# A change to a kernel

A Trainium2 kernel in Tile for eight cores. Each change is traced through the code before it is run; then its result is given, and at the end why.

## The inputs

From the reference program:

~~~python
D_MODEL = 1024
BATCH = 1
SEQ = 1024
DEPTH = 2
HEAD_DIM = 64
SWA_HEADS = 8
SWA_KV_HEADS = 2
SWA_WINDOW = 128
SWA_BLOCK = SWA_WINDOW
RWKV_HEADS = 8
RWKV_DIM = RWKV_HEADS * HEAD_DIM
RWKV_W_LORA = 64
RWKV_A_LORA = 64
RWKV_G_LORA = 128
RWKV_GN_EPS = 64e-5
NSA_HEADS = 16
NSA_KV_HEADS = 4
CMP_LEN = 32
CMP_STRIDE = 16
CMP_HIDDEN = 256
SEL_LEN = 64
N_SEL = 8
NSA_WINDOW = 256
NSA_QBLOCK = 64
N_BRANCH = 3
D_FF = 2816
CONV_WIDTH = 3
NORM_EPS = 1e-6
N_EVEN = (DEPTH + 1) // 2
N_ODD = DEPTH // 2
SWA_Q_COLS = SWA_HEADS * HEAD_DIM
SWA_KV_COLS = SWA_KV_HEADS * HEAD_DIM
SWA_COLS = SWA_Q_COLS + 2 * SWA_KV_COLS
RWKV_SPLITS = (RWKV_DIM, RWKV_DIM, RWKV_DIM, RWKV_W_LORA, RWKV_A_LORA, RWKV_G_LORA)
RWKV_COLS = sum(RWKV_SPLITS)
HY_COLS = SWA_COLS + RWKV_COLS
HY_OUT = SWA_Q_COLS + RWKV_DIM
NSA_KV_COLS = NSA_KV_HEADS * HEAD_DIM
NSA_SPLITS = (NSA_HEADS * HEAD_DIM,) + (NSA_KV_COLS,) * 6 + (NSA_HEADS * N_BRANCH,)
NSA_COLS = sum(NSA_SPLITS)
~~~

The reference program's inputs, by name, type and shape, before any split over the cores:

~~~text
x: bfloat16 [1, 1024, 1024]
mix_pre_g: bfloat16 [2, 1024]
mix_post_g: bfloat16 [2, 1024]
ffn_pre_g: bfloat16 [2, 1024]
ffn_post_g: bfloat16 [2, 1024]
hy_w_in: bfloat16 [1, 1024, 2560]
hy_w_out: bfloat16 [1, 1024, 1024]
swa_sinks: bfloat16 [1, 8]
rwkv_mu: bfloat16 [1, 1792]
rwkv_w0: bfloat16 [1, 512]
rwkv_w2: bfloat16 [1, 64, 512]
rwkv_a0: bfloat16 [1, 512]
rwkv_a2: bfloat16 [1, 64, 512]
rwkv_g2: bfloat16 [1, 128, 512]
rwkv_k_k: bfloat16 [1, 512]
rwkv_k_a: bfloat16 [1, 512]
rwkv_r_k: bfloat16 [1, 8, 64]
rwkv_ln_g: bfloat16 [1, 512]
rwkv_ln_b: bfloat16 [1, 512]
nsa_w_in: bfloat16 [1, 1024, 2608]
nsa_w_out: bfloat16 [1, 1024, 1024]
nsa_cmp_pos_k: bfloat16 [1, 32, 64]
nsa_cmp_w1_k: bfloat16 [1, 32, 64, 256]
nsa_cmp_w2_k: bfloat16 [1, 256, 64]
nsa_cmp_pos_v: bfloat16 [1, 32, 64]
nsa_cmp_w1_v: bfloat16 [1, 32, 64, 256]
nsa_cmp_w2_v: bfloat16 [1, 256, 64]
ffn_w_up: bfloat16 [2, 1024, 5632]
ffn_conv_w: bfloat16 [2, 3, 2816]
ffn_conv_b: bfloat16 [2, 2816]
ffn_w_down: bfloat16 [2, 2816, 1024]
~~~

## The kernel

This version passes the check below. Parts that the changes do not touch are left out, as marked.

~~~python
import numpy as np
import ml_dtypes
from concourse import mybir
import concourse.bass as bass
from concourse.kernels.custom_comms import mesh
BF = mybir.dt.bfloat16
F32 = mybir.dt.float32
I32 = mybir.dt.int32
ACT = mybir.ActivationFunctionType
ALU = mybir.AluOpType
AX = mybir.AxisListType.X
GROUPS = [list(range(8))]
ds = bass.ds
NEG = -1e30
SELV = 3e38
def input_shard_spec():
    return {"x": (None, ("core_a", "core_b", "hbm"), None)}
def _bf(a):
    return np.asarray(a, np.float32).astype(ml_dtypes.bfloat16)
def _tables():
    t = {}
    t["ident"] = _bf(np.eye(128))
# ... lines 23 to 39 left out
    t["mlow"] = _bf(np.tile((same & (s > u)).astype(np.float32), (1, 4)))
    sc = np.ones((128, 512), np.float32)
# ... lines 42 to 122 left out
def kernel(tc, ins, outs):
    nc = tc.nc
    V, S, G, PE, SY = nc.vector, nc.scalar, nc.gpsimd, nc.tensor, nc.sync
# ... lines 126 to 128 left out
    par = ppe % 2
    with tc.sbuf_pool(name="st", bufs=1) as st, tc.sbuf_pool(name="w1", bufs=1) as wp, \
            tc.sbuf_pool(name="tmp", bufs=2) as tp, \
            tc.psum_pool(name="pb", bufs=4) as pb, tc.psum_pool(name="pd", bufs=2) as pd:
        def PB(shape, dt=F32):
            return pb.tile(shape, dt, tag="b", name="psb")
        def PD(shape, dt=F32):
            return pd.tile(shape, dt, tag="d", name="psd")
        def load_const(n, dt, pre=None, parts=None):
            a = tabs[n]
            src = a[:, :] if pre is None else a[ds(pre, 1)].rearrange("o p f -> p (o f)")
            t = st.tile([src.shape[0], src.shape[1]], dt, name="c_" + n)
            SY.dma_start(out=t[:], in_=src)
            return t
        def mm(out, l, r, a=True, z=True):
            return PE.matmul(out, l, r, start=a, stop=z)
        x = st.tile([128, 1024], F32, name="xres")
        xb = tp.tile([128, 1024], BF, name="xb", tag="b2k", bufs=4)
        SY.dma_start(out=xb[:], in_=ins["x"][0])
        def row_bc(ap, n, name, pool=tp, tag=None):
            t = pool.tile([128, n], BF, name=name, tag=tag or name)
            SY.dma_start(out=t[:], in_=ap.to_broadcast([128, n]) if False else ap.partition_broadcast(128))
            return t
        def grow(nm, l):
            return row_bc(ins[nm][l], 1024, "grow", wp, tag="gpre" if "pre" in nm else "gpost")
        g_mix_pre = grow("mix_pre_g", 0)
        ident = load_const("ident", BF)
        w_in = wp.tile([128, 8, 652], BF, tag="w_up", name="w_in")
        hw = ins["hy_w_in"][0].rearrange("(n p) c -> p n c", p=128)
        g4 = pid // 4
        for o, src in ((0, 768 + pid * 64), (64, 1280 + pid * 64), (128, 640 + g4 * 64), (192, 1792 + pid * 64),
                       (256, pid * 64), (320, 512 + g4 * 64)):
            SY.dma_start(out=w_in[:, :, o:o + 64], in_=hw[:, :, ds(src, 64)])
        SY.dma_start(out=w_in[:, :, 384:640], in_=hw[:, :, 2304:2560])
        NCOL = 24
        cb16 = st.tile([128, NCOL], BF, name="cb16")
        V.memset(cb16[:], 0.0)
        def col(c, p0, src, n):
            SY.dma_start(out=cb16[p0:p0 + n, c:c + 1], in_=src.rearrange("(p o) -> p o", o=1))
        mu = ins["rwkv_mu"][0]
# ... lines 169 to 179 left out
        SY.dma_start(out=cb16[:, 9:10], in_=ins["swa_sinks"][0][ds(pid, 1)].partition_broadcast(128))
        cols = st.tile([128, NCOL], F32, name="cols")
        V.tensor_copy(cols[:], cb16[:])
        omu = st.tile([128, 4], F32, name="omu")
        V.tensor_scalar(out=omu[:], in0=cols[:, 0:4], scalar1=-1.0, scalar2=1.0, op0=ALU.mult, op1=ALU.add)
        half = st.tile([128, 2], F32, name="half")
        V.tensor_scalar(out=half[:], in0=cols[:, 4:6], scalar1=0.5, scalar2=None, op0=ALU.mult)
        oka = st.tile([128, 1], F32, name="oka")
        V.tensor_scalar(out=oka[:], in0=cols[:, 7:8], scalar1=-1.0, scalar2=1.0, op0=ALU.mult, op1=ALU.add)
        sink = cols[:, 9:10]
        w2a = st.tile([128, 64], BF, name="w2a")
        SY.dma_start(out=w2a[0:64, :], in_=ins["rwkv_w2"][0][:, ds(pid * 64, 64)])
        SY.dma_start(out=w2a[64:128, :], in_=ins["rwkv_a2"][0][:, ds(pid * 64, 64)])
        g2 = st.tile([128, 64], BF, name="g2")
        SY.dma_start(out=g2[:], in_=ins["rwkv_g2"][0][:, ds(pid * 64, 64)])
# ... lines 195 to 203 left out
        def sync_after(inst, dep):
            tc.add_manual_dep(inst.ins, dep.ins.name,
                              mybir.DependencyInfo(mybir.DependencyClass.Sync, mybir.DependencyReason.DATA),
                              reason="bulk load order")
        def load_wout(src, split, deps=None):
            t = wp.tile([128, 8, 1024], BF, tag="w_out", name="w_out")
            if split:
                for e in range(2):
                    SY.dma_start(out=t[64 * e:64 * e + 64, :, :],
                                 in_=src[512 * e:512 * e + 512, :].rearrange("(n p) c -> p n c", p=64))
            else:
                d = SY.dma_start(out=t[:], in_=src.rearrange("(n p) c -> p n c", p=128))
                if deps is not None:
                    deps.append(d)
            return t
        def load_dn(l, i, deps=None):
            dn = ins["ffn_w_down"][l].rearrange("(r q) c -> q r c", r=8)
            n = 128 if i < 2 else 96
            t = wp.tile([128, 8, 1024], BF, tag="w_out" if i == 2 else "w_dn%d" % i, name="w_dn%d" % i)
            d = SY.dma_start(out=t[0:n], in_=dn[128 * i:128 * i + n])
            if deps is not None:
                deps.append(d)
            return t
        def load_ffn(l, deps=None):
            d = {}
            wd = [load_dn(l, 0, deps), load_dn(l, 1, deps)]
            up = ins["ffn_w_up"][l].rearrange("(n p) c -> p n c", p=128)
            wu = wp.tile([128, 8, 704], BF, tag="w_up", name="w_up")
            SY.dma_start(out=wu[:, :, 0:352], in_=up[:, :, ds(pid * 352, 352)])
            SY.dma_start(out=wu[:, :, 352:704], in_=up[:, :, ds(2816 + pid * 352, 352)])
            cv16 = wp.tile([128, 3, 4], BF, tag="cv16", name="cv16")
            cv = wp.tile([128, 3, 4], F32, tag="cv", name="cv")
            V.memset(cv16[:], 0.0)
            for i in range(3):
                n = 128 if i < 2 else 96
                SY.dma_start(out=cv16[0:n, i, 0:3],
                             in_=ins["ffn_conv_w"][l][:, ds(pid * 352 + 128 * i, n)].rearrange("j p -> p j"))
                SY.dma_start(out=cv16[0:n, i, 3:4],
                             in_=ins["ffn_conv_b"][l][ds(pid * 352 + 128 * i, n)].rearrange("(p o) -> p o", o=1))
            V.tensor_copy(cv[:], cv16[:])
            wd.append(load_dn(l, 2, None))
            d.update(wu=wu, cv=cv, wd=wd, post=lambda: grow("ffn_post_g", l))
            return d
        g_mix_post = grow("mix_post_g", 0)
        w_out = load_wout(ins["hy_w_out"][0], True)
        ffn = load_ffn(0)
        V.tensor_copy(x[:], xb[:])
        ss0 = st.tile([128, 2], F32, name="ss0")
        def rsqrt(v, n):
            ti = tp.tile([128, 8], I32, name="rs_i")
            y = tp.tile([128, 3, 8], F32, name="rs_y")
            a = tp.tile([128, 2, 8], F32, name="rs_a")
            V.tensor_scalar(out=ti[:, :n], in0=v.bitcast(I32), scalar1=1, scalar2=None, op0=ALU.logical_shift_right)
            V.tensor_scalar(out=y[:, 0, :n].bitcast(I32), in0=ti[:, :n], scalar1=-1.0, scalar2=1597463007.0,
                            op0=ALU.mult, op1=ALU.add)
            for m, c in enumerate((3.0, 12.0)):
                V.tensor_tensor(out=a[:, 0, :n], in0=y[:, m, :n], in1=y[:, m, :n], op=ALU.mult)
                V.tensor_tensor(out=a[:, 1, :n], in0=a[:, 0, :n], in1=v, op=ALU.mult)
                V.scalar_tensor_tensor(out=y[:, m + 1, :n], in0=a[:, 1, :n], scalar=c, in1=y[:, m, :n],
                                       op0=ALU.subtract, op1=ALU.mult)
            return y[:, 2, :n]
        def rsqrt1(ss):
            v = tp.tile([128, 1], F32, name="q_v")
            h = tp.tile([128, 1], F32, name="q_h")
            V.tensor_scalar(out=h[:], in0=ss[:, 0:1], scalar1=0.25, scalar2=256e-6, op0=ALU.mult, op1=ALU.add)
            V.scalar_tensor_tensor(out=v[:], in0=ss[:, 1:2], scalar=0.25, in1=h[:], op0=ALU.mult, op1=ALU.add)
            ti = tp.tile([128, 1], I32, name="q_i")
            y = tp.tile([128, 3], F32, name="q_y")
            a = tp.tile([128, 2], F32, name="q_a")
            V.tensor_scalar(out=ti[:], in0=v[:].bitcast(I32), scalar1=1, scalar2=None, op0=ALU.logical_shift_right)
            V.tensor_scalar(out=y[:, 0:1].bitcast(I32), in0=ti[:], scalar1=-1.0, scalar2=1597463007.0,
                            op0=ALU.mult, op1=ALU.add)
            for n, c in enumerate((3.0, 12.0)):
                V.scalar_tensor_tensor(out=a[:, n:n + 1], in0=y[:, n:n + 1], scalar=v[:], in1=y[:, n:n + 1],
                                       op0=ALU.mult, op1=ALU.mult)
                V.scalar_tensor_tensor(out=y[:, n + 1:n + 2], in0=a[:, n:n + 1], scalar=c, in1=y[:, n:n + 1],
                                       op0=ALU.subtract, op1=ALU.mult)
            return y[:, 2:3]
        def halves(ss, src, ns=(0, 1)):
            for n in ns:
                junk = tp.tile([128, 512], BF, name="junk")
                S.activation(junk[:], src(n), ACT.Square, accum_out=ss[:, n:n + 1])
        def H(t, n):
            return t[:, 512 * n:512 * n + 512]
        def gather_h(g, ss=None):
            if ss is None:
                ss = tp.tile([128, 2], F32, name="ss")
                halves(ss, lambda n: H(x, n))
            xg = tp.tile([128, 1024], BF, name="xg", tag="b2k", bufs=4)
            r = rsqrt1(ss)
            V.tensor_tensor(out=H(xg, 0), in0=H(x, 0), in1=H(g, 0), op=ALU.mult)
            G.tensor_tensor(out=H(xg, 1), in0=H(x, 1), in1=H(g, 1), op=ALU.mult)
            dg = tp.tile([128, 128], BF, name="dg")
            V.tensor_scalar(out=dg[:], in0=ident[:], scalar1=r, scalar2=None, op0=ALU.mult)
            out = []
            for n in range(2):
                pt = PB([128, 4, 128])
                for k in range(4):
                    mm(pt[:, k, :], xg[:, 512 * n + 128 * k:512 * n + 128 * k + 128], dg[:])
                mine = tp.tile([128, 4, 128], BF, name="mine")
                if n == 0:
                    V.tensor_copy(mine[:], pt[:])
                else:
                    S.activation(mine[:], pt[:], ACT.Copy)
                hT = wp.tile([128, 8, 4, 128], BF, tag="hT%d" % n, name="hT%d" % n)
                mesh.tile_mesh_allgather_device(tc, hT[:], mine[:], "R p k t -> S p R k t", replica_groups=GROUPS)
                out.append(hT)
            return out
        def post_add(pm, g, want=True):
            ss = tp.tile([128, 2], F32, name="ss")
            mg = tp.tile([128, 1024], F32, name="mg", tag="f4k")
            halves(ss, lambda n: pm[:, n, :])
            for n in range(2):
                V.tensor_tensor(out=H(mg, n), in0=pm[:, n, :], in1=H(g, n), op=ALU.mult)
            r = rsqrt1(ss)
            s2 = tp.tile([128, 2], F32, name="ss") if want else None
            for n in range(2):
                V.scalar_tensor_tensor(out=H(x, n), in0=H(mg, n), scalar=r, in1=H(x, n), op0=ALU.mult, op1=ALU.add)
                if want:
                    halves(s2, lambda _: H(x, n), (n,))
            return s2
        def fl(t):
            return t[:].rearrange("p a b -> p (a b)")
        def proj(ps, w, c0, m, hT, part=None):
            for kh in ((0, 1) if part is None else (part,)):
                for hf in range(2):
                    for k in range(4):
                        mm(ps[0:m, hf, :], w[:, 4 * kh + k, c0:c0 + m], hT[kh][:, 4 * hf:4 * hf + 4, k, :],
                           kh + k == 0, kh == 1 and k == 3)
        def proj2(w, hT, c0, c1, m=128):
            ps = [PD([128, 2, 512]), PD([128, 2, 512])]
            for part in range(2):
                for p_, c in zip(ps, (c0, c1)):
                    proj(p_, w, c, m, hT, part)
            return ps
        def layer0(hT):
            with tc.sbuf_pool(name="l0", bufs=1) as L, tc.sbuf_pool(name="l0t", bufs=2) as lt:
                TAGS = dict(thw="u1", Lx="u1", Apa="u1", tha="u2", Apb="u2", ld="u3", ATa="u3", Lc="u4", ATb="u4",
                            lo="u5", Xa="u5", vT="u6", Xb="u6")
                def T(shape, name, dt=BF):
                    return L.tile(shape, dt, name=name, tag=TAGS.get(name, name))
                ps, ps_lo = proj2(w_in, hT, 0, 384)
                t1 = tp.tile([128, 1024], F32, name="t1", tag="f4k")
                S.activation(t1[:], fl(ps), ACT.Copy, scale=omu[:, 0:1])
                r = T([128, 512], "r")
                k = T([128, 512], "k")
                for dst, a in ((r, 0), (k, 64)):
                    V.scalar_tensor_tensor(out=dst[0:64, 1:512], in0=fl(ps)[a:a + 64, 0:511], scalar=cols[a:a + 64, 0:1],
                                           in1=t1[a:a + 64, 1:512], op0=ALU.mult, op1=ALU.add)
# ... lines 353 to 356 left out
                def shifted(c0, ci, name, ps=None):
                    if ps is None:
                        ps = PD([128, 2, 512])
                        proj(ps, w_in, c0, 128, hT)
                    t1 = tp.tile([128, 1024], F32, name="t1", tag="f4k")
                    S.activation(t1[:], fl(ps), ACT.Copy, scale=omu[:, ci:ci + 1])
                    o = T([128, 1024], name)
                    V.scalar_tensor_tensor(out=o[:, 1:1024], in0=fl(ps)[:, 0:1023], scalar=cols[:, ci:ci + 1],
                                           in1=t1[:, 1:1024], op0=ALU.mult, op1=ALU.add)
                    V.tensor_copy(o[:, 0:1], t1[:, 0:1])
                    return o
# ... lines 368 to 386 left out
                EP = T([128, 512], "EP")
                S.activation(EP[:], Lc[:], ACT.Exp)
                EN = T([128, 512], "EN")
                S.activation(EN[:], Lc[:], ACT.Exp, scale=-1.0)
                EX = T([128, 512], "EX")
                S.activation(EX[:], Lx[:], ACT.Exp)
                EC = T([128, 8], "EC", F32)
# ... lines 394 to 422 left out
                AR = T([128, 4, 2, 128], "AR")
# ... lines 424 to 449 left out
                AM = T([128, 8, 512], "AM")
                Ap = [T([128, 8, 128], "Apa"), T([128, 8, 128], "Apb")]
                ApT = [T([128, 8, 128], "ATa"), T([128, 8, 128], "ATb")]
                X = [T([128, 8, 128], "Xa"), T([128, 8, 128], "Xb")]
# ... lines 454 to 514 left out
                X = X[xi]
                MT = T([64, 2, 8, 64], "MT")
# ... lines 517 to 527 left out
                RT = T([64, 8, 128], "RT")
# ... lines 529 to 554 left out
                O = T([128, 8, 128], "O")
                for h in range(2):
# ... lines 557 to 564 left out
                    mean = lt.tile([128, 4], F32, name="mean")
                    V.reduce_sum(mean[:], py[:], axis=AX)
                    V.tensor_scalar(out=mean[:], in0=mean[:], scalar1=1.0 / 64, scalar2=None, op0=ALU.mult)
                    yc = lt.tile([128, 4, 64], F32, name="yc")
                    bc = lambda a: a.rearrange("p (c o) -> p c o", o=1).to_broadcast([128, 4, 64])
                    V.tensor_tensor(out=yc[:], in0=py[:], in1=bc(mean[:]), op=ALU.subtract)
                    ysq = lt.tile([128, 4, 64], F32, name="ysq")
                    S.activation(ysq[:], yc[:], ACT.Square)
                    var = lt.tile([128, 4], F32, name="var")
# ... lines 574 to 579 left out
                    vb = lt.tile([128, 4, 64], F32, name="vb")
# ... lines 581 to 613 left out
                for a in range(2):
# ... lines 615 to 618 left out
                    PT = lt.tile([128, 8, 128], BF, name="swaPT")
# ... lines 620 to 623 left out
                    for b in range(4):
                        i = 4 * a + b
                        if i > 0:
                            mm(pO[:, i, :], PT[:, 2 * b, :], Vt[:, i - 1, 0:64], True, False)
                        mm(pO[:, i, :], PT[:, 2 * b + 1, :], Vt[:, i, 0:64], i == 0, True)
                V.tensor_tensor(out=O[:, :, 0:64], in0=pO[:],
                                in1=rec[:].rearrange("p (c o) -> p c o", o=1).to_broadcast([128, 8, 64]), op=ALU.mult)
                pt = PB([128, 8, 128], BF)
                for i in range(8):
                    PE.transpose(pt[:, i, :], O[:, i, :], ident[:])
                os_ = tp.tile([128, 8, 128], BF, name="os_", tag="b2k", bufs=4)
                V.tensor_copy(os_[:, 0:4], pt[:, 0:4])
                S.activation(os_[:, 4:8], pt[:, 4:8], ACT.Copy)
                orc = tp.tile([128, 8, 128], BF, name="orc", tag="b2k", bufs=4)
                mesh.tile_mesh_alltoall_device(tc, orc[:], os_[:], replica_groups=GROUPS)
                pm = PD([128, 2, 512])
                for n in range(2):
                    for kk in range(8):
                        mm(pm[:, n, :], orc[:, kk, :], w_out[:, kk, 512 * n:512 * n + 512], kk == 0, kk == 7)
                return post_add(pm, g_mix_post)
        def ffn_layer(f, g, ss, want=True):
            hT = gather_h(g, ss)
            wu, cv, wd = f["wu"], f["cv"], f["wd"]
            recs = []
            for i in range(3):
                m = 128 if i < 2 else 96
                if i == 0:
                    pg, pv = proj2(wu, hT, 0, 352)
                else:
                    pg = PD([128, 2, 512])
                    proj(pg, wu, 128 * i, m, hT)
                c1 = tp.tile([128, 1024], F32, name="c1", tag="f4k")
                S.activation(c1[0:m], fl(pg)[0:m], ACT.Identity, scale=cv[0:m, i, 2:3], bias=cv[0:m, i, 3:4])
                V.scalar_tensor_tensor(out=c1[0:m, 1:1024], in0=fl(pg)[0:m, 0:1023], scalar=cv[0:m, i, 1:2],
                                       in1=c1[0:m, 1:1024], op0=ALU.mult, op1=ALU.add)
                V.scalar_tensor_tensor(out=c1[0:m, 2:1024], in0=fl(pg)[0:m, 0:1022], scalar=cv[0:m, i, 0:1],
                                       in1=c1[0:m, 2:1024], op0=ALU.mult, op1=ALU.add)
                ge = tp.tile([128, 1024], BF, name="ge", tag="b2k", bufs=4)
                S.activation(ge[0:m], c1[0:m], ACT.Gelu_apprx_tanh)
                if i > 0:
                    pv = PD([128, 2, 512])
                    proj(pv, wu, 352 + 128 * i, m, hT)
                ac = tp.tile([128, 8, 128], BF, name="ac", tag="b2k", bufs=4)
                V.tensor_tensor(out=ac[0:m].rearrange("p a b -> p (a b)"), in0=fl(pv)[0:m], in1=ge[0:m], op=ALU.mult)
                rc = tp.tile([128, 8, 128], BF, name="rc", tag="rc%d" % i, bufs=1)
                mesh.tile_mesh_alltoall_device(tc, rc[0:m], ac[0:m], replica_groups=GROUPS)
                recs.append(rc)
            pm = PD([128, 2, 512])
            def dn(i, kk, n):
                m = 128 if i < 2 else 96
                return mm(pm[:, n, :], recs[i][0:m, kk, :], wd[i][0:m, kk, 512 * n:512 * n + 512],
                          i == 0 and kk == 0, i == 2 and kk == 7)
            for i in range(2):
                for kk in range(8):
                    for n in range(2):
                        dn(i, kk, n)
            for n in range(2):
                for kk in range(8):
                    last = dn(2, kk, n)
            return post_add(pm, f["post"](), want), last
        halves(ss0, lambda n: H(xb, n))
        hT = gather_h(g_mix_pre, ss0)
        ss = layer0(hT)
        ss, last = ffn_layer(ffn, grow("ffn_pre_g", 0), ss)
        g_mix_pre = grow("mix_pre_g", 1)
        nw = wp.tile([128, 8, 652], BF, tag="w_up", name="w_in")
        nsw = ins["nsa_w_in"][0].rearrange("(n p) c -> p n c", p=128)
        gq = pid // 2
        nd = SY.dma_start(out=nw[:, :, 0:256], in_=nsw[:, :, ds(gq * 256, 256)])
        sync_after(nd, last)
        for j, o in enumerate((1024, 1280, 1536, 2048, 1792, 2304)):
            SY.dma_start(out=nw[:, :, 256 + 64 * j:320 + 64 * j], in_=nsw[:, :, ds(o + gq * 64, 64)])
        SY.dma_start(out=nw[:, :, 640:652], in_=nsw[:, :, ds(2560 + gq * 12, 12)])
        with tc.sbuf_pool(name="l1", bufs=1) as L, tc.sbuf_pool(name="l1t", bufs=2) as np1:
            def T(shape, name, dt=BF):
                return L.tile(shape, dt, name=name)
            def LC(n, dt, pre=None, rows=None, dst=None):
                a = tabs[n]
                src = a[:, :] if pre is None else a[ds(pre, 1)].rearrange("o p f -> p (o f)")
                if dst is None:
                    t = T([src.shape[0], src.shape[1]], "c_" + n, dt)
                    dst = t[:]
                else:
                    t = None
                SY.dma_start(out=dst, in_=src)
                return t
            parS = pid % 2
            Q = T([128, 4, 4, 128], "Q")
            ksT = T([128, 1024], "ksT")
            kwT = T([75, 1280], "kwT")
            kcT = T([74, 64], "kcT")
            LC("qcon", BF, gq, dst=Q[64:128].rearrange("p a b c -> p (a b c)"))
            LC("kcon", BF, dst=ksT[64:128, :])
            LC("kwcon", BF, dst=kwT[64:75, :])
            LC("kccon", BF, dst=kcT[64:74, :])
            tri = LC("tri", BF, parS)
            triT = LC("triT", BF, parS)
# ... lines 721 to 732 left out
            for nm in ("k", "v"):
                w1 = T([128, 16, 256], "cw1" + nm)
                SY.dma_start(out=w1[:], in_=ins["nsa_cmp_w1_" + nm][0].rearrange("(m l) d f -> (l d) m f", l=2))
                w2 = T([128, 2, 64], "cw2" + nm)
                SY.dma_start(out=w2[:], in_=ins["nsa_cmp_w2_" + nm][0].rearrange("(a p) d -> p a d", p=128))
                po = T([128, 16], "cpo" + nm)
                pa = ins["nsa_cmp_pos_" + nm][0].rearrange("(m l) d -> l d m", l=2)
                for l in range(2):
                    SY.dma_start(out=po[64 * l:64 * l + 64, :], in_=pa[l])
                w1s.append(w1)
                w2s.append(w2)
                poss.append(po)
            pbias = T([128, 4], "pbias", F32)
            pp_ = PB([128, 4])
# ... lines 747 to 752 left out
            hT = gather_h(g_mix_pre, ss)
            hTd = [t[:].rearrange("p (i w) k t -> p w i k t", w=2) for t in hT]
            ps, ps2 = proj2(nw, hT, 256, 384)
            kc2 = [T([128, 1024], "kc2"), T([128, 1024], "vc2")]
            for a in range(2):
                sr = fl(ps)[64 * a:64 * a + 64, :]
                first = V.tensor_copy(kc2[a][0:64, :], sr)
                S.activation(kc2[a][64:128, 0:1023], sr[:, 1:1024], ACT.Copy)
            g_mix_post = grow("mix_post_g", 1)
            with_dep = []
            w_out = load_wout(ins["nsa_w_out"][0], False, with_dep)
            ffn = load_ffn(1, with_dep)
            for d in with_dep:
                sync_after(d, first)
            V.tensor_copy(ksT[0:64, :], fl(ps2)[0:64, :])
            S.activation(kwT[0:64, 256:1280], fl(ps2)[64:128, :], ACT.Copy)
            for m in range(2):
                pq = PB([128, 512])
                for k in range(8):
                    mm(pq[:], nw[:, k, 128 * m:128 * m + 128], hTd[k // 4][:, ds(par, 1), :, k % 4, :], k == 0, k == 7)
                for e in range(2):
                    dst = Q[0:64, :, 2 * m + e, :]
                    src = pq[64 * e:64 * e + 64, :].rearrange("p (i t) -> p i t", i=4)
                    if e == 0:
                        V.tensor_scalar(out=dst, in0=src, scalar1=0.125, scalar2=None, op0=ALU.mult)
                    else:
                        S.activation(dst, src, ACT.Copy, scale=0.125)
            vcm = T([64, 64], "vcm")
            for a in range(2):
# ... lines 782 to 787 left out
                for fh in range(2):
                    S.activation(hd[:, fh, :], ph[:, fh, :], ACT.Gelu_apprx_tanh, bias=pbias[:, 2 * a + fh:2 * a + fh + 1])
                po = PB([64, 64])
                for fh in range(2):
                    if a == 0:
                        mm(po[:, 0:63], w2s[0][:, fh, :], hd[:, fh, :], fh == 0, fh == 1)
                    else:
                        mm(po[0:63, :], hd[:, fh, :], w2s[1][:, fh, :], fh == 0, fh == 1)
                if a == 0:
                    V.tensor_copy(kcT[0:64, 0:63], po[:, 0:63])
                else:
                    V.tensor_copy(vcm[0:63, :], po[0:63, :])
            pg = PB([128, 4, 12])
            for i in range(4):
                for k in range(8):
                    mm(pg[:, i, :], hTd[k // 4][:, ds(par, 1), i, k % 4, :], nw[:, k, 640:652], k == 0, k == 7)
            gate = T([128, 4, 12], "gate", F32)
            S.activation(gate[:], pg[:], ACT.Tanh, scale=0.5)
            V.tensor_scalar(out=gate[:], in0=gate[:], scalar1=0.5, scalar2=0.5, op0=ALU.mult, op1=ALU.add)
            ps = PD([128, 2, 512])
            proj(ps, nw, 512, 128, hT)
            vv = T([128, 1024], "vv")
            V.tensor_copy(vv[:, 0:512], ps[:, 0, :])
            S.activation(vv[:, 512:1024], ps[:, 1, :], ACT.Copy)
            VS = T([128, 8, 65], "VS")
            VW = T([128, 10, 65], "VW")
# ... lines 814 to 825 left out
            NM = [T([128, 32], "NM%d" % i) for i in range(4)]
            NW = [T([128, 4], "NW%d" % i) for i in range(4)]
            def cmp_branch(i):
# ... lines 829 to 832 left out
                nm = np1.tile([128, 4], F32, name="cnm")
                V.reduce_max(nm[:], pc[:], axis=AX)
                V.tensor_scalar(out=nm[:], in0=nm[:], scalar1=-1e20, scalar2=None, op0=ALU.max)
                e4 = np1.tile([128, 4, 64], F32, name="e4")
                V.tensor_tensor(out=e4[:], in0=pc[:], in1=b4(nm[:]), op=ALU.subtract)
                S.activation(e4[:], e4[:], ACT.Exp)
                sm = np1.tile([128, 4], F32, name="csm")
# ... lines 840 to 842 left out
                pnb = np1.tile([128, 4, 64], BF, name="pnb")
                G.tensor_tensor(out=pnb[:], in0=e4[:], in1=b4(sm[:]), op=ALU.mult)
                e5 = np1.tile([128, 4, 64], F32, name="e5")
                V.tensor_tensor(out=e5[:], in0=e4[:], in1=b4(sm[:]), op=ALU.mult)
                pgs = np1.tile([128, 65], F32, name="pgs")
                V.memset(pgs[:, 0:1], 0.0)
                V.reduce_sum(pgs[:, 1:65], e5[:].rearrange("p r c -> p c r"), axis=AX)
                imp = np1.tile([128, 16], F32, name="imp")
                imb = np1.tile([128, 16], F32, name="imb")
# ... lines 852 to 855 left out
                m8 = np1.tile([128, 8], F32, name="m8")
# ... lines 857 to 867 left out
                pcs = np1.tile([64, 4, 128], BF, name="pcs")
# ... lines 869 to 872 left out
                oacc = np1.tile([128, 4, 64], F32, name="oacc", bufs=4)
# ... lines 874 to 888 left out
            def win_max(i):
                mx = np1.tile([128, 4], F32, name="wmx")
                for a in range(2):
                    pS = PD([128, 2, 512])
                    for b in range(2):
                        mm(pS[:, b, 0:384], Q[0:75, i, 2 * a + b, :], kwT[0:75, ds(par * 128 + 256 * i, 384)], True, False)
                        mm(pS[:, b, 0:384], ident[:], wm[:], False, True)
                    V.reduce_max(mx[:, 2 * a:2 * a + 2], pS[:, :, 0:384], axis=AX)
                V.tensor_scalar(out=NW[i][:], in0=mx[:], scalar1=-1.0, scalar2=None, op0=ALU.mult)
                put_max(i, 2)
            def sel_max(i):
                nk = 256 * (i + 1)
                hp = 2 if nk <= 512 else 1
                mx = np1.tile([128, 4], F32, name="smx")
# ... lines 903 to 919 left out
            def soft_pv(i, kind):
# ... lines 921 to 924 left out
                for b in range(nb):
# ... lines 926 to 938 left out
                    P = np1.tile([128, 4, 128], BF, name="Pexp", bufs=4)
# ... lines 940 to 943 left out
                sc = np1.tile([128, 4], F32, name="sc%d" % kind)
                V.reciprocal(sc[:], po[:, :, 64])
                V.tensor_tensor(out=sc[:], in0=sc[:], in1=gi[i][:, kind, :], op=ALU.mult)
                ot = np1.tile([128, 4, 64], F32, name="ot%d" % kind)
                V.tensor_tensor(out=ot[:], in0=po[:, :, 0:64], in1=b4(sc[:]), op=ALU.mult)
                return ot
            def finish(i, osl):
                ob = np1.tile([128, 256], BF, name="ob")
                V.tensor_tensor(out=ob[:].rearrange("p (a b) -> p a b", b=64), in0=oaccs[i][:], in1=osl[:], op=ALU.add)
                pot = PB([128, 2, 128], BF)
                for m in range(2):
                    PE.transpose(pot[:, m, :], ob[:, 128 * m:128 * m + 128], ident[:])
                for w in range(2):
                    V.tensor_copy(osd[:, 2 * i + w], pot[:])
# ... lines 958 to 963 left out
            for i in range(4):
                ow = soft_pv(i, 2)
                G.tensor_tensor(out=oaccs[i][:], in0=oaccs[i][:], in1=ow[:], op=ALU.add)
                if i < 3:
                    win_max(i + 1)
# ... lines 969 to 973 left out
            orv = T([128, 8, 2, 128], "orv")
            mesh.tile_mesh_alltoall_device(tc, orv[:].rearrange("p s a b -> p s (a b)"),
                                           osd[:].rearrange("p s a b -> p s (a b)"), replica_groups=GROUPS)
            pm = PD([128, 2, 512])
            orw = orv[:].rearrange("p (g w) a b -> p w g a b", w=2)
            for n in range(2):
                for kk in range(8):
                    mm(pm[:, n, :], orw[:, ds(par, 1), kk // 2, kk % 2, :], w_out[:, kk, 512 * n:512 * n + 512],
                       kk == 0, kk == 7)
            ss = post_add(pm, g_mix_post)
        ffn_layer(ffn, grow("ffn_pre_g", 1), ss, False)
        xo = tp.tile([128, 1024], BF, name="xo", tag="b2k", bufs=4)
        V.tensor_copy(xo[:], x[:])
        xa = wp.tile([128, 8, 1024], BF, tag="w_out", name="xa")
        mesh.tile_mesh_allgather_device(tc, xa[:], xo[:], "R p d -> S p R d", replica_groups=GROUPS)
        SY.dma_start(out=outs[0][0].rearrange("(r p) d -> p r d", p=128), in_=xa[:])
~~~

## The check

Each version is built for the chip and then run in the instruction-level simulator with its race detector on. The run must end, and the outputs must be finite and agree with the reference within bounds. A version can fail by a data race, a semaphore race, a deadlock, NaN or inf, wrong values, a read of memory that it has not written, or a refusal by the build. The simulator fills memory that was never written with NaN and refuses most reads of bytes that still belong to an earlier tile. Tile gives a tile its slot at its first write; tiles of one tag take their slots in the order in which the code first writes them, while other ready work may be reordered; a deadlock over slots is found when the kernel is built.

## Change 1, to the kernel above

~~~diff
--- before.py
+++ after.py
@@ -241,14 +241,18 @@
                 SY.dma_start(out=cv16[0:n, i, 3:4],
                              in_=ins["ffn_conv_b"][l][ds(pid * 352 + 128 * i, n)].rearrange("(p o) -> p o", o=1))
             V.tensor_copy(cv[:], cv16[:])
-            wd.append(load_dn(l, 2, None))
-            d.update(wu=wu, cv=cv, wd=wd, post=lambda: grow("ffn_post_g", l))
+            late = []
+            wd.append(load_dn(l, 2, late))
+            d.update(wu=wu, cv=cv, wd=wd, late=late)
             return d
         g_mix_post = grow("mix_post_g", 0)
         w_out = load_wout(ins["hy_w_out"][0], True)
         ffn = load_ffn(0)
         V.tensor_copy(x[:], xb[:])
-        ss0 = st.tile([128, 2], F32, name="ss0")
+        eps = st.tile([128, 1], F32, name="eps")
+        V.memset(eps[:], 1e-6)
+        one = st.tile([128, 1], F32, name="one")
+        V.memset(one[:], 1.0)
         def rsqrt(v, n):
             ti = tp.tile([128, 8], I32, name="rs_i")
             y = tp.tile([128, 3, 8], F32, name="rs_y")
@@ -262,77 +266,114 @@
                 V.scalar_tensor_tensor(out=y[:, m + 1, :n], in0=a[:, 1, :n], scalar=c, in1=y[:, m, :n],
                                        op0=ALU.subtract, op1=ALU.mult)
             return y[:, 2, :n]
-        def rsqrt1(ss):
-            v = tp.tile([128, 1], F32, name="q_v")
-            h = tp.tile([128, 1], F32, name="q_h")
-            V.tensor_scalar(out=h[:], in0=ss[:, 0:1], scalar1=0.25, scalar2=256e-6, op0=ALU.mult, op1=ALU.add)
-            V.scalar_tensor_tensor(out=v[:], in0=ss[:, 1:2], scalar=0.25, in1=h[:], op0=ALU.mult, op1=ALU.add)
-            ti = tp.tile([128, 1], I32, name="q_i")
-            y = tp.tile([128, 3], F32, name="q_y")
-            a = tp.tile([128, 2], F32, name="q_a")
-            V.tensor_scalar(out=ti[:], in0=v[:].bitcast(I32), scalar1=1, scalar2=None, op0=ALU.logical_shift_right)
-            V.tensor_scalar(out=y[:, 0:1].bitcast(I32), in0=ti[:], scalar1=-1.0, scalar2=1597463007.0,
-                            op0=ALU.mult, op1=ALU.add)
-            for n, c in enumerate((3.0, 12.0)):
-                V.scalar_tensor_tensor(out=a[:, n:n + 1], in0=y[:, n:n + 1], scalar=v[:], in1=y[:, n:n + 1],
-                                       op0=ALU.mult, op1=ALU.mult)
-                V.scalar_tensor_tensor(out=y[:, n + 1:n + 2], in0=a[:, n:n + 1], scalar=c, in1=y[:, n:n + 1],
-                                       op0=ALU.subtract, op1=ALU.mult)
-            return y[:, 2:3]
         def halves(ss, src, ns=(0, 1)):
             for n in ns:
                 junk = tp.tile([128, 512], BF, name="junk")
                 S.activation(junk[:], src(n), ACT.Square, accum_out=ss[:, n:n + 1])
         def H(t, n):
             return t[:, 512 * n:512 * n + 512]
-        def gather_h(g, ss=None):
-            if ss is None:
-                ss = tp.tile([128, 2], F32, name="ss")
-                halves(ss, lambda n: H(x, n))
-            xg = tp.tile([128, 1024], BF, name="xg", tag="b2k", bufs=4)
-            r = rsqrt1(ss)
-            V.tensor_tensor(out=H(xg, 0), in0=H(x, 0), in1=H(g, 0), op=ALU.mult)
-            G.tensor_tensor(out=H(xg, 1), in0=H(x, 1), in1=H(g, 1), op=ALU.mult)
-            dg = tp.tile([128, 128], BF, name="dg")
-            V.tensor_scalar(out=dg[:], in0=ident[:], scalar1=r, scalar2=None, op0=ALU.mult)
-            out = []
+        def table(func, dep):
+            d = tp.tile([128, 1], F32, name="dmy")
+            S.activation(d[:], dep, func, scale=0.0, bias=one[:])
+        def inv_rms(src, bias):
+            l = tp.tile([128, 1], F32, name="q_l")
+            r = tp.tile([128, 1], F32, name="q_r")
+            S.activation(l[:], src, ACT.Ln, scale=1.0 / 1024, bias=bias)
+            S.activation(r[:], l[:], ACT.Exp, scale=-0.5)
+            return r
+        def prep(g, src=None):
+            src = x if src is None else src
+            ss = tp.tile([128, 2], F32, name="ssA")
+            halves(ss, lambda n: H(src, n))
+            A = tp.tile([128, 1], F32, name="sA")
+            V.tensor_tensor(out=A[:], in0=ss[:, 0:1], in1=ss[:, 1:2], op=ALU.add)
+            xg = tp.tile([128, 1024], BF, name="xg", tag="xg", bufs=1)
+            for n in range(2):
+                (V if src is not x else G).tensor_tensor(out=H(xg, n), in0=H(src, n), in1=H(g, n), op=ALU.mult)
+            return A, xg
+        def warm(n, dep):
+            pw = PB([128, 512])
+            for _ in range(n):
+                mm(pw[:], ident[:], dep)
+        def spread(srcs, nwarm=8):
+            mine = tp.tile([128, 8, 128], BF, name="mine", bufs=1)
             for n in range(2):
                 pt = PB([128, 4, 128])
                 for k in range(4):
-                    mm(pt[:, k, :], xg[:, 512 * n + 128 * k:512 * n + 128 * k + 128], dg[:])
-                mine = tp.tile([128, 4, 128], BF, name="mine")
+                    for j, (t, dg) in enumerate(srcs):
+                        mm(pt[:, k, :], t[:, 512 * n + 128 * k:512 * n + 128 * k + 128], dg[:], j == 0, j == len(srcs) - 1)
+                V.tensor_copy(mine[:, 4 * n:4 * n + 2], pt[:, 0:2])
+                S.activation(mine[:, 4 * n + 2:4 * n + 4], pt[:, 2:4], ACT.Copy)
+            if nwarm:
+                warm(nwarm, mine[:, 4:8, :])
+            hT = [wp.tile([128, 8, 2, 128], BF, tag="hT%d" % c, name="hT%d" % c) for c in range(4)]
+            with tc.collective(replica_groups=GROUPS, shared_outs=[t[:] for t in hT], sems=4) as cc:
+                incs = [cc.remote_dma_broadcast_einops(hT[c][:], mine[:, 2 * c:2 * c + 2], remote_sem=cc.sems[c],
+                                                       repeat="R p k t -> S p R k t") for c in range(4)]
+                for c in range(4):
+                    cc.wait_inc(cc.sems[c], incs[c], acquire=[hT[c][:]])
+            return hT
+        def diag(r, r2=None):
+            dg = tp.tile([128, 128], BF, name="dg")
+            if r2 is None:
+                V.tensor_scalar(out=dg[:], in0=ident[:], scalar1=r[:], scalar2=None, op0=ALU.mult)
+            else:
+                V.tensor_scalar(out=dg[:], in0=ident[:], scalar1=r[:], scalar2=r2[:], op0=ALU.mult, op1=ALU.mult)
+            return dg
+        def gather_first(pre):
+            A, xg = pre
+            r = inv_rms(A[:], eps[:])
+            table(ACT.Tanh, r[:])
+            return spread([(xg, diag(r))])
+        def cross(pm, g_post, pre, g_next, func):
+            mg = tp.tile([128, 1024], F32, name="mg", tag="f4k")
+            ss = tp.tile([128, 2], F32, name="ss")
+            if g_next is not None:
+                A, xg = pre
+                mgg = tp.tile([128, 1024], BF, name="mgg", tag="b2k", bufs=4)
+                sb = tp.tile([128, 2], F32, name="sb")
+                sc = tp.tile([128, 2], F32, name="sc")
+            h = tp.tile([128, 1], F32, name="q_h")
+            for n in range(2):
+                halves(ss, lambda _: pm[n][:], (n,))
+                V.tensor_tensor(out=H(mg, n), in0=pm[n][:], in1=H(g_post, n), op=ALU.mult)
                 if n == 0:
-                    V.tensor_copy(mine[:], pt[:])
+                    V.tensor_scalar(out=h[:], in0=ss[:, 0:1], scalar1=1.0 / 1024, scalar2=1e-6, op0=ALU.mult, op1=ALU.add)
                 else:
-                    S.activation(mine[:], pt[:], ACT.Copy)
-                hT = wp.tile([128, 8, 4, 128], BF, tag="hT%d" % n, name="hT%d" % n)
-                mesh.tile_mesh_allgather_device(tc, hT[:], mine[:], "R p k t -> S p R k t", replica_groups=GROUPS)
-                out.append(hT)
-            return out
-        def post_add(pm, g, want=True):
-            ss = tp.tile([128, 2], F32, name="ss")
-            mg = tp.tile([128, 1024], F32, name="mg", tag="f4k")
-            halves(ss, lambda n: pm[:, n, :])
+                    r1 = inv_rms(ss[:, 1:2], h[:])
+                if g_next is not None:
+                    halves(sc, lambda _: H(mg, n), (n,))
+                    jk = tp.tile([128, 512], BF, name="junkv")
+                    V.scalar_tensor_tensor(out=jk[:], in0=H(mg, n), scalar=2.0, in1=H(x, n), op0=ALU.mult, op1=ALU.mult,
+                                           accum_out=sb[:, n:n + 1])
+                    if n == 0:
+                        V.tensor_tensor(out=H(mgg, n), in0=H(mg, n), in1=H(g_next, n), op=ALU.mult)
+            if g_next is None:
+                return mg, r1
+            t = tp.tile([128, 4], F32, name="q_t")
+            V.tensor_tensor(out=t[:, 0:1], in0=sb[:, 0:1], in1=sb[:, 1:2], op=ALU.add)
+            V.tensor_tensor(out=t[:, 1:2], in0=sc[:, 0:1], in1=sc[:, 1:2], op=ALU.add)
+            V.tensor_scalar(out=t[:, 2:3], in0=t[:, 1:2], scalar1=r1[:], scalar2=t[:, 0:1], op0=ALU.mult, op1=ALU.add)
+            V.tensor_scalar(out=t[:, 3:4], in0=t[:, 2:3], scalar1=r1[:], scalar2=A[:], op0=ALU.mult, op1=ALU.add)
+            r2 = inv_rms(t[:, 3:4], eps[:])
+            V.tensor_tensor(out=H(mgg, 1), in0=H(mg, 1), in1=H(g_next, 1), op=ALU.mult)
+            if func is not None:
+                table(func, r2[:])
+            hT = spread([(xg, diag(r2)), (mgg, diag(r2, r1))])
             for n in range(2):
-                V.tensor_tensor(out=H(mg, n), in0=pm[:, n, :], in1=H(g, n), op=ALU.mult)
-            r = rsqrt1(ss)
-            s2 = tp.tile([128, 2], F32, name="ss") if want else None
-            for n in range(2):
-                V.scalar_tensor_tensor(out=H(x, n), in0=H(mg, n), scalar=r, in1=H(x, n), op0=ALU.mult, op1=ALU.add)
-                if want:
-                    halves(s2, lambda _: H(x, n), (n,))
-            return s2
+                V.scalar_tensor_tensor(out=H(x, n), in0=H(mg, n), scalar=r1[:], in1=H(x, n), op0=ALU.mult, op1=ALU.add)
+            return hT
         def fl(t):
             return t[:].rearrange("p a b -> p (a b)")
         def proj(ps, w, c0, m, hT, part=None):
-            for kh in ((0, 1) if part is None else (part,)):
+            for c in (range(4) if part is None else (part,)):
                 for hf in range(2):
-                    for k in range(4):
-                        mm(ps[0:m, hf, :], w[:, 4 * kh + k, c0:c0 + m], hT[kh][:, 4 * hf:4 * hf + 4, k, :],
-                           kh + k == 0, kh == 1 and k == 3)
+                    for k in range(2):
+                        mm(ps[0:m, hf, :], w[:, 2 * c + k, c0:c0 + m], hT[c][:, 4 * hf:4 * hf + 4, k, :],
+                           c + k == 0, c == 3 and k == 1)
         def proj2(w, hT, c0, c1, m=128):
             ps = [PD([128, 2, 512]), PD([128, 2, 512])]
-            for part in range(2):
+            for part in range(4):
                 for p_, c in zip(ps, (c0, c1)):
                     proj(p_, w, c, m, hT, part)
             return ps
@@ -636,13 +677,13 @@
                 S.activation(os_[:, 4:8], pt[:, 4:8], ACT.Copy)
                 orc = tp.tile([128, 8, 128], BF, name="orc", tag="b2k", bufs=4)
                 mesh.tile_mesh_alltoall_device(tc, orc[:], os_[:], replica_groups=GROUPS)
-                pm = PD([128, 2, 512])
+                table(ACT.Ln, es[:, 0:1])
+                pm = [PB([128, 512]), PB([128, 512])]
                 for n in range(2):
                     for kk in range(8):
-                        mm(pm[:, n, :], orc[:, kk, :], w_out[:, kk, 512 * n:512 * n + 512], kk == 0, kk == 7)
-                return post_add(pm, g_mix_post)
-        def ffn_layer(f, g, ss, want=True):
-            hT = gather_h(g, ss)
+                        mm(pm[n][:], orc[:, kk, :], w_out[:, kk, 512 * n:512 * n + 512], kk == 0, kk == 7)
+                return pm
+        def ffn_layer(f, hT):
             wu, cv, wd = f["wu"], f["cv"], f["wd"]
             recs = []
             for i in range(3):
@@ -653,11 +694,13 @@
                     pg = PD([128, 2, 512])
                     proj(pg, wu, 128 * i, m, hT)
                 c1 = tp.tile([128, 1024], F32, name="c1", tag="f4k")
-                S.activation(c1[0:m], fl(pg)[0:m], ACT.Identity, scale=cv[0:m, i, 2:3], bias=cv[0:m, i, 3:4])
+                ev = S.activation(c1[0:m], fl(pg)[0:m], ACT.Identity, scale=cv[0:m, i, 2:3], bias=cv[0:m, i, 3:4])
                 V.scalar_tensor_tensor(out=c1[0:m, 1:1024], in0=fl(pg)[0:m, 0:1023], scalar=cv[0:m, i, 1:2],
                                        in1=c1[0:m, 1:1024], op0=ALU.mult, op1=ALU.add)
                 V.scalar_tensor_tensor(out=c1[0:m, 2:1024], in0=fl(pg)[0:m, 0:1022], scalar=cv[0:m, i, 0:1],
                                        in1=c1[0:m, 2:1024], op0=ALU.mult, op1=ALU.add)
+                if i == 0:
+                    first = ev
                 ge = tp.tile([128, 1024], BF, name="ge", tag="b2k", bufs=4)
                 S.activation(ge[0:m], c1[0:m], ACT.Gelu_apprx_tanh)
                 if i > 0:
@@ -668,10 +711,11 @@
                 rc = tp.tile([128, 8, 128], BF, name="rc", tag="rc%d" % i, bufs=1)
                 mesh.tile_mesh_alltoall_device(tc, rc[0:m], ac[0:m], replica_groups=GROUPS)
                 recs.append(rc)
-            pm = PD([128, 2, 512])
+            table(ACT.Ln, ge[:, 0:1])
+            pm = [PB([128, 512]), PB([128, 512])]
             def dn(i, kk, n):
                 m = 128 if i < 2 else 96
-                return mm(pm[:, n, :], recs[i][0:m, kk, :], wd[i][0:m, kk, 512 * n:512 * n + 512],
+                return mm(pm[n][:], recs[i][0:m, kk, :], wd[i][0:m, kk, 512 * n:512 * n + 512],
                           i == 0 and kk == 0, i == 2 and kk == 7)
             for i in range(2):
                 for kk in range(8):
@@ -680,12 +724,18 @@
             for n in range(2):
                 for kk in range(8):
                     last = dn(2, kk, n)
-            return post_add(pm, f["post"](), want), last
-        halves(ss0, lambda n: H(xb, n))
-        hT = gather_h(g_mix_pre, ss0)
-        ss = layer0(hT)
-        ss, last = ffn_layer(ffn, grow("ffn_pre_g", 0), ss)
-        g_mix_pre = grow("mix_pre_g", 1)
+            return pm, last, first
+        hT = gather_first(prep(g_mix_pre, xb))
+        g_next = grow("ffn_pre_g", 0)
+        pre = prep(g_next)
+        pm = layer0(hT)
+        hT = cross(pm, g_mix_post, pre, g_next, ACT.Gelu_apprx_tanh)
+        g_post = grow("ffn_post_g", 0)
+        g_next = grow("mix_pre_g", 1)
+        pre = prep(g_next)
+        pm, last, early = ffn_layer(ffn, hT)
+        for d in ffn["late"]:
+            sync_after(d, early)
         nw = wp.tile([128, 8, 652], BF, tag="w_up", name="w_in")
         nsw = ins["nsa_w_in"][0].rearrange("(n p) c -> p n c", p=128)
         gq = pid // 2
@@ -705,8 +755,10 @@
                     dst = t[:]
                 else:
                     t = None
-                SY.dma_start(out=dst, in_=src)
+                late(SY.dma_start(out=dst, in_=src))
                 return t
+            def late(d):
+                sync_after(d, early)
             parS = pid % 2
             Q = T([128, 4, 4, 128], "Q")
             ksT = T([128, 1024], "ksT")
@@ -732,13 +784,13 @@
             w1s, w2s, poss = [], [], []
             for nm in ("k", "v"):
                 w1 = T([128, 16, 256], "cw1" + nm)
-                SY.dma_start(out=w1[:], in_=ins["nsa_cmp_w1_" + nm][0].rearrange("(m l) d f -> (l d) m f", l=2))
+                late(SY.dma_start(out=w1[:], in_=ins["nsa_cmp_w1_" + nm][0].rearrange("(m l) d f -> (l d) m f", l=2)))
                 w2 = T([128, 2, 64], "cw2" + nm)
-                SY.dma_start(out=w2[:], in_=ins["nsa_cmp_w2_" + nm][0].rearrange("(a p) d -> p a d", p=128))
+                late(SY.dma_start(out=w2[:], in_=ins["nsa_cmp_w2_" + nm][0].rearrange("(a p) d -> p a d", p=128)))
                 po = T([128, 16], "cpo" + nm)
                 pa = ins["nsa_cmp_pos_" + nm][0].rearrange("(m l) d -> l d m", l=2)
                 for l in range(2):
-                    SY.dma_start(out=po[64 * l:64 * l + 64, :], in_=pa[l])
+                    late(SY.dma_start(out=po[64 * l:64 * l + 64, :], in_=pa[l]))
                 w1s.append(w1)
                 w2s.append(w2)
                 poss.append(po)
@@ -750,7 +802,7 @@
                         mm(pp_[:, 2 * a + fh:2 * a + fh + 1], w1s[a][:, m, 128 * fh:128 * fh + 128], poss[a][:, m:m + 1],
                            m == 0, m == 15)
             V.tensor_copy(pbias[:], pp_[:])
-            hT = gather_h(g_mix_pre, ss)
+            hT = cross(pm, g_post, pre, g_next, ACT.Gelu_apprx_tanh)
             hTd = [t[:].rearrange("p (i w) k t -> p w i k t", w=2) for t in hT]
             ps, ps2 = proj2(nw, hT, 256, 384)
             kc2 = [T([128, 1024], "kc2"), T([128, 1024], "vc2")]
@@ -760,6 +812,8 @@
                 S.activation(kc2[a][64:128, 0:1023], sr[:, 1:1024], ACT.Copy)
             g_mix_post = grow("mix_post_g", 1)
             with_dep = []
+            g_next = grow("ffn_pre_g", 1)
+            pre = prep(g_next)
             w_out = load_wout(ins["nsa_w_out"][0], False, with_dep)
             ffn = load_ffn(1, with_dep)
             for d in with_dep:
@@ -769,7 +823,7 @@
             for m in range(2):
                 pq = PB([128, 512])
                 for k in range(8):
-                    mm(pq[:], nw[:, k, 128 * m:128 * m + 128], hTd[k // 4][:, ds(par, 1), :, k % 4, :], k == 0, k == 7)
+                    mm(pq[:], nw[:, k, 128 * m:128 * m + 128], hTd[k // 2][:, ds(par, 1), :, k % 2, :], k == 0, k == 7)
                 for e in range(2):
                     dst = Q[0:64, :, 2 * m + e, :]
                     src = pq[64 * e:64 * e + 64, :].rearrange("p (i t) -> p i t", i=4)
@@ -800,7 +854,7 @@
             pg = PB([128, 4, 12])
             for i in range(4):
                 for k in range(8):
-                    mm(pg[:, i, :], hTd[k // 4][:, ds(par, 1), i, k % 4, :], nw[:, k, 640:652], k == 0, k == 7)
+                    mm(pg[:, i, :], hTd[k // 2][:, ds(par, 1), i, k % 2, :], nw[:, k, 640:652], k == 0, k == 7)
             gate = T([128, 4, 12], "gate", F32)
             S.activation(gate[:], pg[:], ACT.Tanh, scale=0.5)
             V.tensor_scalar(out=gate[:], in0=gate[:], scalar1=0.5, scalar2=0.5, op0=ALU.mult, op1=ALU.add)
@@ -974,16 +1028,21 @@
             orv = T([128, 8, 2, 128], "orv")
             mesh.tile_mesh_alltoall_device(tc, orv[:].rearrange("p s a b -> p s (a b)"),
                                            osd[:].rearrange("p s a b -> p s (a b)"), replica_groups=GROUPS)
-            pm = PD([128, 2, 512])
+            pm = [PB([128, 512]), PB([128, 512])]
             orw = orv[:].rearrange("p (g w) a b -> p w g a b", w=2)
             for n in range(2):
                 for kk in range(8):
-                    mm(pm[:, n, :], orw[:, ds(par, 1), kk // 2, kk % 2, :], w_out[:, kk, 512 * n:512 * n + 512],
+                    mm(pm[n][:], orw[:, ds(par, 1), kk // 2, kk % 2, :], w_out[:, kk, 512 * n:512 * n + 512],
                        kk == 0, kk == 7)
-            ss = post_add(pm, g_mix_post)
-        ffn_layer(ffn, grow("ffn_pre_g", 1), ss, False)
+            hT = cross(pm, g_mix_post, pre, g_next, ACT.Gelu_apprx_tanh)
+        g_post = grow("ffn_post_g", 1)
+        pm, last, early = ffn_layer(ffn, hT)
+        for d in ffn["late"]:
+            sync_after(d, early)
+        mg, r1 = cross(pm, g_post, None, None, None)
         xo = tp.tile([128, 1024], BF, name="xo", tag="b2k", bufs=4)
-        V.tensor_copy(xo[:], x[:])
+        for n in range(2):
+            V.scalar_tensor_tensor(out=H(xo, n), in0=H(mg, n), scalar=r1[:], in1=H(x, n), op0=ALU.mult, op1=ALU.add)
         xa = wp.tile([128, 8, 1024], BF, tag="w_out", name="xa")
         mesh.tile_mesh_allgather_device(tc, xa[:], xo[:], "R p d -> S p R d", replica_groups=GROUPS)
         SY.dma_start(out=outs[0][0].rearrange("(r p) d -> p r d", p=128), in_=xa[:])
~~~

### Trace

1. The hunks in order.
 - `load_ffn`: `w_dn2` (tag `w_out`) now records its DMA in `late`; `post` is gone.
 - `ss0` goes; `eps` and `one`, both [128,1] F32, come.
 - Helpers: `rsqrt1`, `gather_h` and `post_add` go. `table`, `inv_rms`, `prep`, `warm`, `spread`, `diag`, `gather_first` and `cross` come. New tags are `dmy`, `q_l`, `q_r`, `ssA`, `sA`, `xg`, `junkv`, `sb`, `sc`, `q_t`; `mine` becomes one slot of [128,8,128]; `hT` becomes four [128,8,2,128] tiles on four semaphores.
 - `proj`/`proj2`: four chunks of two k.
 - `layer0`: a `table` on `es[:, 0:1]`; `pm` becomes two PB tiles.
 - `ffn_layer`: `first = ev`, a `table` on `ge[:, 0:1]`, `pm` as two PB tiles.
 - Main: `prep`/`cross` calls, `sync_after` on late loads, `hTd[k // 2]`, and a last residual add into `xo`.

2. Chunk indexing. `mine[:, 4n+k]` holds model block 4n+k. Chunk c sends `mine[:, 2*c:2*c + 2]`. `proj` reads `w[:, 2*c + k]` with `hT[c][:, 4hf:4hf+4, k, :]`: c=0,k=0 is block 0 with start; c=2,k=1 is block 5; c=3,k=1 is block 7 with stop. `hTd[k // 2]` with `k % 2` gives k=5 as chunk 2, slot 1. Byte count is 4 × 4096 per partition against 2 × 8192 before. These agree.

3. The norm algebra. The squared norm of x + r1·mg is A + r1·(2x·mg) + r1²·mg². The code forms `t[:,2] = sc*r1 + sb` and `t[:,3] = t[:,2]*r1 + A`, with the factor 2 in `scalar=2.0`. `h` is ss0/1024 + 1e-6, and `inv_rms(ss[:, 1:2], h[:])` adds ss1/1024, so r1 covers both halves. `inv_rms` is exp(-0.5·ln(·)), the inverse root. `xg` is scaled by r2 and `mgg` by r2·r1 in the two `diag` calls. The sum is the normed new x times g. The form is right.

4. Can the two-source accumulation in `spread` lose a partial sum? `pt` [128,4,128] F32 is one 2 KiB bank. The Trainium skill's PSUM page says `first_mm` clears the written bits of the whole bank on the quadrants touched, not the data. For k=0, j=0 starts and j=1 adds, then k=1 starts. The k=0 group is finished by then, and its data stay. For k=3, the same. With matmuls kept in the loop order `for k` outside `for j`, no open group is cleared, and same-bank TensorE pairs in Tile keep queue order.

5. PSUM slots under tag `b`, four slots. After FFN 0 the order of first writes is pm0, pm1, `pp_`, pt, pt, pw. `pp_` is released by `V.tensor_copy(pbias[:], pp_[:])`; pm0 and pm1 are last read in `cross` before `spread` writes pt. No PB tile waits on a later one, so no cycle shows here. PE reads `mine[:, 4:8, :]`, 512 columns, into `pw`, exactly one bank.

6. Small-tile slots. `q_r` has two slots: r1, then r2; r1 is read last in the x update, before the next `cross` takes a slot. `dg` has two slots for the two diags of one `spread`. `xg` has one slot: each `prep` comes after the previous `spread` in code order, so the write waits for the matmul reads. `gpre` is read by `prep` and again by `cross` as `g_next`; the following `grow` comes after that `cross`.

7. The late loads. `d` for `w_dn2` is traced in `load_ffn`, and `early` is the first `ACT.Identity` of the FFN, traced later. Does that close a cycle? `early` needs `wu`, `cv` and `hT`; none is written by `w_dn2`. `w_dn2` is read only by `dn(2, ...)`, after `early`. Its slot is freed by the mixer's output matmuls, also ahead of `early`. The edge is acyclic by the printed lines.

8. The collective. `cc.wait_inc(cc.sems[c], incs[c], acquire=[hT[c][:]])` pairs one semaphore with one tile. The Trainium skill does not say how this helper guards reuse of `mine`; the printed lines do not settle it.

9. The table preloads. `table` runs `S.activation(d[:], dep, func, scale=0.0, bias=one[:])` with `d` [128,1], so `dep` must have 128 valid partitions. `gather_first` and `cross` give it `r[:]` and `r2[:]`, both written on 128 partitions by `inv_rms`. `one` is filled by `V.memset(one[:], 1.0)`. For `es[:, 0:1]` the writer is in left-out lines, so nothing is concluded about it.

10. Who writes `ge[:, 0:1]`? The new line `table(ACT.Ln, ge[:, 0:1])` stands after the `for i in range(3)` loop, so `ge` is the tile of i=2. At i=0 and i=1, m=128 and `S.activation(ge[0:m], c1[0:m], ...)` fills all partitions. At i=2, `m = 128 if i < 2 else 96` gives 96, so the only write is `ge[0:96]`. Partitions 96 to 127 of that tile have no writer.

11. Does anything else put valid bytes there? `ge` takes a slot of tag `b2k`, which has four slots. Before it in layer 0 come `xb`, `os_`, `orc`, the `mgg` of `cross`, then `ge` and `ac` for i=0 and i=1. The ninth tile, `ge` of i=2, follows eight others, so its slot held an earlier tile. Bytes in partitions 96 to 127 therefore still belong to that earlier tile. The existing reads use `ge[0:m]`, bounded at 96; the new read is unbounded.

12. Does `scale=0.0` make the read harmless? The operand is still read across 128 partitions to produce `d[:]`. The simulator refuses these bytes of an earlier tile at the read itself, even with `scale=0.0`; had they been unwritten NaN, 0·NaN + 1 would still be NaN. That `d` is never consumed does not undo the read.

13. The remaining places. The last `cross` passes `g_next` None and returns `mg, r1` before any use of `mgg`, `sb` or `sc`. `xo` is filled in both halves. Added SBUF is a few KiB, and the total cannot be formed from the printed lines.

14. Weighing. The read of `ge[96:128, 0:1]` occurs on every schedule and in the first FFN. The `mine` reuse and `es` are only open points. The forecast is that the simulator will stop at this activation with a read of another tile's bytes.

Verdict before the run: it reads memory that it has not written, or goes out of bounds (chance of passing: 5 in 100).

### Result

The version read memory that it had not written, or went out of bounds.

~~~text
concourse.bass_interp.WorkerFailure: Worker process crashed during simulation: 1 (exit code 1), 2 (exit code 1), 3 (exit code 1), 4 (exit code 1), 5 (exit code 1), 6 (exit code 1), 7 (exit code 1), 8 (exit code 1)
Worker 1 raised RuntimeError: Attempt to read data for sbuf tensor ge_1395 (id: 178) accessed memory that's potentially conflicting with
- ge_1314 (line 704, id: 170)
(The other workers' errors are in this exception's `raised`, and on stderr.)
~~~

## Trying a fix

Step 10 found this. In the message `ge_1395` is the `ge` of i=2, and `ge_1314`, named with line 704, is the `ge` of i=0, four `b2k` tiles earlier. The repair must bound the operand, output and bias of `table` to the 96 written partitions.

~~~diff
--- before.py
+++ after.py
@@ -273,7 +273,7 @@
         def H(t, n):
             return t[:, 512 * n:512 * n + 512]
-        def table(func, dep):
+        def table(func, dep, m=128):
             d = tp.tile([128, 1], F32, name="dmy")
-            S.activation(d[:], dep, func, scale=0.0, bias=one[:])
+            S.activation(d[0:m], dep, func, scale=0.0, bias=one[0:m])
         def inv_rms(src, bias):
             l = tp.tile([128, 1], F32, name="q_l")
@@ -712,5 +712,5 @@
                 mesh.tile_mesh_alltoall_device(tc, rc[0:m], ac[0:m], replica_groups=GROUPS)
                 recs.append(rc)
-            table(ACT.Ln, ge[:, 0:1])
+            table(ACT.Ln, ge[0:m, 0:1], m)
             pm = [PB([128, 512]), PB([128, 512])]
             def dn(i, kk, n):
~~~

After the loop `m` is 96, so the read covers only partitions that the Gelu wrote; the `m` inside `dn` is local to it. Both FFN layers share this line, and the other `table` calls keep 128. No space or slot changes. The risk is a fault behind this stop: the four-semaphore collective, reuse of the single `mine`, or the values of the second layer. Chance of passing: 76 in 100.

The patched version passed the check.

The run confirms that bounding operand, output and bias to `m`, 96 after the loop, removes the refused read, and that nothing behind it fails the check; it was not run on a chip. The patch cures the fault for the check. It adds no order and gives up no part of the change: the `Ln` preload stays after the loop in both FFN layers. Its three edits were run only together. The try's "must" is too strong: by the code, an operand written on all 128 partitions would avoid the same read (not run).

## Why change 1 failed

The rule is the checker's: most reads may not touch bytes that still belong to an earlier tile, and the read of this activation may not. The message names the tile that was read and an earlier `ge` with which its memory potentially conflicts; that the bytes are those of partitions 96 to 127 follows from the code and from the patch. Before the change the same short write of the third `ge` was safe, because its only read, in the product with `fl(pv)[0:m]`, used `ge[0:m]`.

By the code a chip's outputs would not suffer: the stale values go only into `d`, tag `dmy`, which nothing reads. A chip was not run.

On a chip. Only the checker objects to this; by the code and the pages no harm to the result on a chip follows (not run).

The trace in hindsight. The forecast before the run was right. Step 10 decided it, by taking the last trip of the loop with m=96. Step 11 holds on recount: `xb`, `os_`, `orc`, `mgg` and two pairs of `ge` and `ac` are eight earlier tiles of tag `b2k` in the printed lines, and by the message the ninth shares a slot with the fifth, the `ge` of i=0. Step 9 left `es[:, 0:1]` open on left-out lines, and step 8 left reuse of `mine` open. The patched version alters neither and passes the check, which settles both for the simulator only. Step 7's late load likewise stands in the patched version. No second fault appeared.

To carry over. When an added dummy or preload instruction takes a loop's last tile as its operand, compare the operand's partition range with what the last trip wrote. In this check, a result that nobody reads does not excuse a read of partitions left from an earlier tile in the same slot.
